# A change to a kernel

A Trainium2 kernel in raw Bass. Each change is traced through the code before it is run; then its result is given, and at the end why.

## The inputs

From the reference program:

~~~python
D_MODEL = 1024
BATCH = 1
SEQ = 512
DEPTH = 1
CHUNK = 64
Q_BLOCK = 128
ROPE_THETA = 10000.0
NORM_EPS = 1e-6
DA_HEADS = 8
DA_HEAD_DIM = 64
DA_V_DIM = 2 * DA_HEAD_DIM
DA_QK_WIDTH = DA_HEADS * 2 * DA_HEAD_DIM
DA_V_WIDTH = DA_HEADS * DA_V_DIM
ML_HEADS = 4
ML_INNER = 2 * D_MODEL
ML_HEAD_DIM = ML_INNER // ML_HEADS
ML_CONV = 4
ML_QKV_BLOCK = 4
MEM_LEN = 256
CA_HEADS = 4
CA_HEAD_DIM = D_MODEL // CA_HEADS
CA_WIDTH = CA_HEADS * CA_HEAD_DIM
N_BRANCH = 3
IN_SIZES = (DA_QK_WIDTH, DA_QK_WIDTH, DA_V_WIDTH, ML_INNER, ML_INNER, CA_WIDTH, N_BRANCH * D_MODEL)
IN_WIDTH = DA_QK_WIDTH * 2 + DA_V_WIDTH + ML_INNER * 2 + CA_WIDTH + N_BRANCH * D_MODEL
N_EXPERTS = 32
TOP_K = 4
D_FF = D_MODEL
SWIGLU_LIMIT = 7.0
SWIGLU_ALPHA = 1.702
kernel_name = 'hybrid_diffattn_mlstm_memxattn_moe_block'
~~~

The reference program's inputs, by name, type and shape:

~~~text
x: float32 [1, 512, 1024]
mem: float32 [1, 256, 1024]
attn_norm_g: float32 [1, 1024]
w_in: float32 [1, 1024, 11264]
b_gate: float32 [1, 3072]
da_q_norm_g: float32 [1, 64]
da_k_norm_g: float32 [1, 64]
da_lambda_q1: float32 [1, 64]
da_lambda_k1: float32 [1, 64]
da_lambda_q2: float32 [1, 64]
da_lambda_k2: float32 [1, 64]
da_subln_g: float32 [1, 128]
ml_conv_w: float32 [1, 4, 2048]
ml_conv_b: float32 [1, 2048]
ml_wq: float32 [1, 512, 4, 4]
ml_wk: float32 [1, 512, 4, 4]
ml_wv: float32 [1, 512, 4, 4]
ml_w_if: float32 [1, 6144, 8]
ml_b_if: float32 [1, 8]
ml_out_norm_g: float32 [1, 2048]
ml_skip: float32 [1, 2048]
mem_norm_g: float32 [1, 1024]
ca_w_kv: float32 [1, 1024, 2048]
ca_q_norm_g: float32 [1, 256]
ca_k_norm_g: float32 [1, 256]
w_branch_da: float32 [1, 1024, 1024]
w_branch_ml: float32 [1, 2048, 1024]
w_branch_ca: float32 [1, 1024, 1024]
w_out: float32 [1, 1024, 1024]
ffn_norm_g: float32 [1, 1024]
router_w: float32 [1, 1024, 32]
router_b: float32 [1, 32]
w_gate_up: float32 [1, 32, 1024, 2048]
b_gate_up: float32 [1, 32, 2048]
w_down: float32 [1, 32, 1024, 1024]
b_down: float32 [1, 32, 1024]
~~~

## The kernel

This version passes the check below. Parts that the changes do not touch are left out, as marked.

~~~python
import math
from contextlib import ExitStack
import numpy as np
import concourse.bass as bass
from concourse import mybir
F32 = mybir.dt.float32
I32 = mybir.dt.int32
R32 = mybir.dt.float32r
ALU = mybir.AluOpType
ACT = mybir.ActivationFunctionType
AX = mybir.AxisListType.X
ds = bass.ds
P = 128
D = 1024
S = 512
# ... lines 16 to 24 left out
NE, TOPK, FF = 32, 4, 1024
# ... lines 26 to 34 left out
NS = 64
# ... lines 36 to 39 left out
COLS = {}
def _cols(layout):
    at = 0
    for name, n in layout:
        COLS[name] = (at, n)
        at += n
    return at
# ... lines 47 to 59 left out
class Core:
    def __init__(self, nc, ctx, A):
        self.nc, self.ctx, self.A = nc, ctx, A
# ... lines 63 to 68 left out
        self.chains = {e: nc.alloc_semaphore(f"{e}_steps") for e in ("dve", "act", "pool")}
# ... lines 70 to 73 left out
    def rounded(self, name, t, n=None, at=0):
        n = n or int(np.prod(t.shape[1:]))
        return self.nc.alloc_sbuf_tensor_at(name, [P, n], R32, offset=self.base[t.name] + 4 * at)
    def place(self, name, n, at, dt=F32, parts=P):
        t = self.nc.alloc_sbuf_tensor_at(name, [parts, n], dt, offset=at)
        self.base[t.name] = at
        return t
    def sem(self, name):
        self.sems.append(self.nc.alloc_semaphore(name))
# ... lines 83 to 87 left out
    def col(self, name, i=0, n=1):
        at = COLS[name][0]
        return self.cols[:, at + i:at + i + n]
# ... lines 91 to 101 left out
def refill(K, sp, q, i):
    sp.dma_start(K.wraw[:, i, :], K.A["w_units"][ds(q * 4 + i, 1)].rearrange("o p n -> (o p) n")).then_inc(K.s_unit[i], 16)
# ... lines 104 to 111 left out
    nc, A = K.nc, K.A
# ... lines 113 to 119 left out
    K.s_prep_lo, K.s_tab = s_lo, s_tab
# ... lines 121 to 150 left out
    K.mem_scaled, K.mem_turned = mem_scaled, mem_turned
    K.mem_hi = lambda act, k: keep_hi(act, KT + k)
    K.mem_lo = lambda dve, k: keep_lo(dve, KT + k)
# ... lines 154 to 234 left out
def stage_da(K, ctx):
    nc, A = K.nc, K.A
    sb = lambda n, s: K.sb("da_" + n, s, ctx=ctx)
    slab, s_w = K.da_slab, K.s_daw
# ... lines 239 to 273 left out
    def _(sp):
        for i in range(4):
            refill(K, sp, 0, i)
        with sp.Fori(1, NH // 2) as hp:
            for par in range(2):
                sp.wait_ge(s_proj, (hp * 2 + (par - 1)) * TT)
                sp.dma_start(slab[par][:], A["w_qkv"][ds(hp * 2 + par, 1)].rearrange("o p k n -> (o p) k n")
                             ).then_inc(s_w[par], 16)
# ... lines 282 to 414 left out
    def _(act):
# ... lines 416 to 433 left out
        def keep_y(h):
            act.wait_ge(s_yT, START + h + 1)
            y = K.y_daT[:, h * S:(h + 1) * S] if isinstance(h, int) else K.y_daT[:, ds(h * S, S)]
# ... lines 437 to 444 left out
        def slab_hi(n, par, i):
            if i == 0:
                act.wait_ge(s_w[par], 16 if isinstance(n, int) else (n - par) * 8 + 16)
# ... lines 448 to 613 left out
def stage_ca(K, ctx):
    nc, A = K.nc, K.A
# ... lines 616 to 637 left out
    K.s_ca_x, K.s_ca_y, K.s_ca_yk = s_xu, s_y, s_yk
# ... lines 639 to 848 left out
    def _(dve):
# ... lines 850 to 882 left out
        def keep_y(n):
            for j in range(4):
                dve.wait_ge(s_y, 4 * n + j + 1)
                nc.vector.tensor_copy(K.y_caT[:, ds((4 * n + j) * S, S)], yb[j % 2][:]).then_inc(s_yk, 1)
# ... lines 887 to 914 left out
def stage_ml(K, ctx):
    nc, A = K.nc, K.A
# ... lines 917 to 962 left out
    at = {what: n for n, what in enumerate(order)}
    def user(u):
        u -= QX * 4
        return at[("x", u)] if u < NX else at[("z", (u - NX) // CT, (u - NX) % CT)]
# ... lines 967 to 972 left out
    K.s_ml_pjk, K.n_ml_pj, K.s_ml_y, K.s_ml_u = s_pjk, len(order), s_y, s_u
# ... lines 974 to 988 left out
    def _(pe):
        def slot(what):
            n = at[what]
# ... lines 992 to 1045 left out
        def scores(h, j):
            if j == 0:
                pe.wait_ge(s_pjk, at[("kq", h, CT - 1)] + 1)
# ... lines 1049 to 1140 left out
    def _(act):
        def took(what):
            if at[what] < AHEAD:
                return xb[at[what]][:]
            act.wait_ge(s_pj, at[what] + 1 - AHEAD)
            return pj[at[what] % 2][:]
# ... lines 1147 to 1230 left out
    def _(pool):
# ... lines 1232 to 1247 left out
        for h in range(MLH):
# ... lines 1249 to 1258 left out
            for c in range(CT if h + 1 < MLH else 2):
                pool.wait_ge(s_u, h * CT + c + 1)
                pool.wait_ge(s_pjk, at[("z", h, c)] + 1)
# ... lines 1262 to 1265 left out
    def _(dve):
# ... lines 1267 to 1374 left out
        dve.wait_ge(s_pjk, at[("z", MLH - 1, CT - 1)] + 1)
# ... lines 1376 to 1381 left out
def stage_mix(K, ctx):
    nc, A = K.nc, K.A
# ... lines 1384 to 1396 left out
    YDA, YCA, YML, MIX = 0, 8, 16, 32
    place = {YDA: (K.y_daT[:], K.rounded("mix_da_lo", K.y_daT), yH[:, 0:KT * S]),
             YCA: (K.y_caT[:], K.rounded("mix_ca_lo", K.y_caT), yH[:, KT * S:]),
             YML: (K.xcT[:], K.rounded("mix_ml_lo", K.xcT), yH[:]),
             MIX: (mixT[:], K.rounded("mix_lo_mix", mixT), mixH[:])}
    def tile_hi(kind, k):
        src, _, hi = place[kind]
        at = ds(k * S, S)
        nc.scalar.activation(hi[:, at], src[:, at], ACT.Copy).then_inc(s_acast, 1)
    def tile_lo(dve, kind, k):
        src, lo, hi = place[kind]
        at = ds(k * S, S)
        dve.wait_ge(s_acast, kind + k + 1)
        nc.vector.tensor_tensor(lo[:, at], src[:, at], hi[:, at].bitcast(F32),
# ... lines 1411 to 1413 left out
    wxh, wxl, wx = yH[:, 0:KT * S], place[YCA][1], K.y_caT[:]
    hn = K.place("rt_hn", TT * D, K.base[yH.name] + 4 * KT * S)[:].rearrange("p (t d) -> p t d", t=TT)
    r0 = K.base[K.xcT.name]
    rt = lambda name, at, n, dt=F32, parts=P: K.place("rt_" + name, n, r0 + 4 * at, dt, parts)
    hnT = [rt(f"hnT{i}", i * D, D) for i in range(2)]
    G = [rt(f"spots{h}", at, 8 * P, R32)[:].rearrange("p (k t r) -> p k t r", k=TOPK, t=2) for h, at in enumerate((4096, 0))]
# ... lines 1420 to 1425 left out
    K.combT, K.bdn = rt("combT", 4096, S, R32, 3 * NE), rt("bdn_split", 5120, D, R32, 3 * NE)
# ... lines 1427 to 1430 left out
    top, at8, names = (rt(n, 7040 + i * 32, TT * 8, dt)[:].rearrange("p (t m) -> p t m", t=TT) for i, (n, dt) in enumerate(
# ... lines 1432 to 1435 left out
    row, rowl, ex = (rt(n, 7856 + i * 16, 16)[:].rearrange("p (k t) -> p k t", k=TOPK)
                     for i, n in enumerate(("row", "rowl", "ex")))
    ss, rs, den, tokf = (rt(n, 7904 + i * 8, m) for i, (n, m) in enumerate(
        (("ss", TT), ("rs", TT), ("den", TT), ("tokf", TT))))
    cnt, nbk, off, lim = (rt(n, 7952 + i * 8, m, parts=NE) for i, (n, m) in enumerate(
# ... lines 1441 to 1443 left out
    keys, above, seated = (rt(n, 8056 + i * NE, NE, parts=NE) for i, n in enumerate(("keys", "above", "seated")))
    key, rank, less = (rt(n, 8152 + 8 * i, 1, parts=NE) for i, n in enumerate(("key", "rank", "less")))
    (s_wx, s_xhi, s_xlo, s_c, s_ss, s_rs, s_hn, s_hd, s_tr, s_trk, s_lg, s_ind, s_pos, s_ex, s_exd, s_rw, s_oh, s_li,
     s_first, s_nb, s_off, s_cb, s_cbT, s_b1, s_bh, s_mhi, s_mlo, s_seat, s_seated, s_rg, s_tk, s_ls, s_dh, s_dl, s_ch) = (K.sem("rt_" + n) for n in (
         "out_units", "out_units_hi", "out_units_lo", "const", "sumsq", "rstd", "hn", "hn_stored", "hnT", "hnT_kept",
         "logits", "chosen", "places", "shifted", "exp", "told", "spots", "listed", "first", "blocks", "offsets",
         "shares", "sharesT", "bias_up", "bias_hi", "moe_hi", "moe_lo", "seat", "seated", "router_gain", "told_tokens",
# ... lines 1451 to 1453 left out
    b_t = lambda a, n=2: a.unsqueeze(1).broadcast_to([P, n, NE])
    b_ke = lambda a: a.unsqueeze(3).broadcast_to([P, TOPK, 2, NE])
    H = [slice(2 * h, 2 * h + 2) for h in range(2)]
    wide4 = wide[:].rearrange("p (k t e) -> p k t e", k=TOPK, t=TT)
    share = K.rec[:].bitcast(F32).rearrange("p (t k f) -> p k t f", t=TT, k=TOPK)[:, :, :, 2]
    lb, pb = K.banks[0:3:2], K.banks[1:6:4]
    block = K.block
    @block.sync
    def _(sp):
        def pairs(q):
            for i in range(RING):
                sp.wait_ge(s_y if i % 2 else s_g, q * 2 + (i // 2 - 1))
                refill(K, sp, q + Q0, i)
        with sp.Fori(1, CA0 // RING + 1) as q:
            pairs(q)
        sp.wait_ge(s_y, KT)
        sp.dma_start(h1, A["x"].rearrange("(t p) d -> p t d", p=P)).then_inc(s_x, 16)
        with sp.Fori(CA0 // RING + 1, ML0 // RING + 1) as q:
            pairs(q)
        sp.wait_ge(s_y, 2 * KT)
        sp.dma_start(wx.rearrange("p (u n) -> p u n", u=4),
                     A["w_units"][4 * Q0 + OUT0 + 4:4 * Q0 + OUT0 + 8].rearrange("u p n -> p u n")).then_inc(s_wx, 16)
        with sp.Fori(0, 2) as it:
            for u in range(12):
                s = it * 4 + u // 3
                if u % 3 == 1:
                    sp.wait_ge(s_half, s + 1)
                else:
                    sp.wait_ge(s_y if u % 3 else s_g, s + (2 * KT + 1))
                refill(K, sp, *unit(it * 3 + (ML0 // RING + 1 + Q0), u))
        for dst, name in ((braw[0:NE, :], "b_gu"), (braw[NE:2 * NE, :], "b_gu"), (gf[:], "g_ffn"), (rw[:], "rw"),
                          (rbias[:], "rb"), (eb[:], "eb"), (tri[:], "tri"), (iota[:], "iota"),
                          (tokf[:], "tokf"), (lim[:], "lim"), (bdn[0:NE, :], "b_dn"), (bdn[NE:2 * NE, :], "b_dn"),
# ... lines 1487 to 1502 stand in the diff
            pe.wait_ge(K.s_wlo, q * 4 + (Q0 * 4 + i + 1))
            for k in range(KT):
                if ready is not None:
                    pe.wait_ge(s_asplit, ready + k + 1)
                w = slice(k * P, (k + 1) * P)
                x = slice((k0 + k) * S, (k0 + k + 1) * S)
                wl, xl = wlo[:, i, w], lo[:, x]
                nc.tensor.matmul(bank[:], whi[:, i, w], hi[:, x], start=(k0 + k == 0), stop=False)
                nc.tensor.matmul(bank[:], whi[:, i, w], xl, start=False, stop=False)
                mm = nc.tensor.matmul(bank[:], wl, hi[:, x], start=False, stop=(k0 + k == depth - 1))
            return mm
        def step(s, par, q, off, kind, depth, ready_y=None):
            pe.wait_ge(s_sg, START - 1 + s)
            mm = product(gb[par], *unit(q, off), xH, xL, 0, KT)
            mm.then_inc(s_g, 1)
            pe.wait_ge(s_m, START - 1 + s)
            _, lo, hi = place[kind]
            for n in range(depth // KT):
                r = None if ready_y is None or (depth > KT and n == 0) else ready_y + n * KT
                mm = product(yb[par], *unit(q, off + 1 + n), hi, lo, n * KT, depth, r)
                if n + 1 < depth // KT:
                    mm.then_inc(s_half, 1)
            mm.then_inc(s_y, 1)
        pe.wait_ge(K.s_ml_pjk, K.n_ml_pj)
        for i in range(2):
            step(i, i, 0, 2 * i, YDA, KT, YDA if i == 0 else None)
        with pe.Fori(1, KT // 2) as it:
            for i in range(2):
                step(it * 2 + i, i, it, 2 * i, YDA, KT)
        pe.wait_ge(s_asplit, YML)
        with pe.Fori(KT // 2, KT) as it:
            for i in range(2):
                step(it * 2 + i, i, it, 2 * i, YCA, KT)
# ... lines 1536 to 1540 left out
        def out(bank, t, j, wh, wl):
            for k in range(2):
                a = slice((2 * j + k) * S + t * P, (2 * j + k) * S + (t + 1) * P)
                w = slice(k * 512, (k + 1) * 512)
                ml = place[MIX][1][:, a]
# ... lines 1546 to 1639 left out
    def _(act):
        chain = Chain(act, K.chains["act"])
        def sigmoid(s, par, col):
            act.wait_ge(s_sg, START - 1 + s)
            chain(nc.scalar.activation(bg[par][:], K.col("b_gate", 0, 24)[:, ds(col, 1)], ACT.Copy))
# ... lines 1645 to 1658 left out
                    tile_hi(nxt, it * 2 + (i - 2 * first))
                    sigmoid(it * 2 + i, i, it * 2 + i)
                chain.restart()
        act.wait_ge(s_y, 2 * KT)
        for k in range(KT, 2 * KT):
            tile_hi(YML, k)
        with act.Fori(0, 2) as it:
            for i in range(4):
                for n in range(3):
                    unit_hi(K, act, *unit(it * 3 + (ML0 // RING + Q0), 3 * i + 2 + n))
                sigmoid(it * 4 + (2 * KT + i), i % 2, it * 4 + (2 * KT + i))
                act.wait_ge(s_add, START + KT + it * 4 + (i + 1))
                tile_hi(MIX, it * 4 + i)
            chain.restart()
        for g in range(2, 4):
            unit_hi(K, act, *unit(OUT0 // RING + Q0, g))
        act.wait_ge(s_y, 3 * KT)
        act.wait_ge(s_wx, 16)
        for u in range(4):
            w = slice(u * 1024, (u + 1) * 1024)
            nc.scalar.activation(wxh[:, w], wx[:, w], ACT.Copy).then_inc(s_xhi, 1)
        act.wait_ge(s_b1, 1)
        nc.scalar.activation(K.moe_bias[0:64, :], braw[:], ACT.Copy).then_inc(s_bh, 1)
        nc.scalar.activation(bdt[NE:2 * NE, :], bdn[NE:2 * NE, :], ACT.Copy).then_inc(s_dh, 1)
        for i in (0, 2):
            nc.scalar.activation(K.bdn[i * NE:(i + 1) * NE, :], bdn[i * NE:(i + 1) * NE, :], ACT.Copy)
        def keep_hnT(t):
            act.wait_ge(s_tr, t + 1)
            if t == 1:
                act.wait_ge(s_dl, 1)
            if t >= 2:
                act.wait_ge(s_lg, t - 1)
            for i in range(2):
# ... lines 1692 to 1698 stand in the diff
            act.wait_ge(s_h, TT + t + 1)
            nc.scalar.activation(hn[:, t, :], h1[:, t, :], ACT.Square, accum_out=ss[:, t:t + 1]).then_inc(s_ss, 1)
            if 0 < t < 3:
                keep_hnT(t - 1)
            if t < 3:
                moe_hi(t)
            if t == 2:
                keep_hnT(2)
        keep_hnT(3)
        for h in range(2):
            act.wait_ge(s_ex, h + 1)
            nc.scalar.activation(ex[:, :, H[h]], ex[:, :, H[h]], ACT.Exp).then_inc(s_exd, 1)
            if h == 0:
                moe_hi(3)
        act.wait_ge(s_cbT, 1)
        nc.scalar.activation(K.combT[:], K.banks[4][0:3 * NE, :], ACT.Copy).then_inc(s_ch, 1)
    @block.gpsimd
    def _(pool):
        for used in (s_sg, s_m, s_add):
            pool.sem_inc(used, START)
        chain = Chain(pool, K.chains["pool"])
        pool.wait_ge(s_m, START + 3 * KT)
        pool.wait_ge(s_add, START + 2 * KT)
        chain(nc.gpsimd.memset(K.moe_bias[64:P, :].bitcast(F32), 0.0))
        chain(nc.gpsimd.memset(K.moe_Xg[:], 0.0))
        pool.wait_ge(s_c, CONSTS)
        rw3 = rw[:].rearrange("p (k e) -> p k e", k=KT)
        nc.gpsimd.tensor_tensor(rw3, rw3, K.col("g_ffn", 0, KT).unsqueeze(2).broadcast_to([P, KT, NE]), ALU.mult).then_inc(s_rg, 1)
        nc.gpsimd.tensor_copy(K.moe_sel[0][:], K.moe_pick[:, 0:1].broadcast_to([P, P]))
        for t in range(TT):
            pool.wait_ge(s_ss, t + 1)
            rstd(pool, nc, chain, rs[:, t:t + 1], ss[:, t:t + 1], D, K.half[:, 0:1]).then_inc(s_rs, 1)
        pool.wait_ge(s_hd, 16 * TT)
        pool.wait_ge(s_first, 1)
        nc.gpsimd.indirect_dma_start(K.moe_Xg[:], None, K.hn_d, bass.IndirectOffsetOnAxis(ap=K.first[:, 0, 0:1], axis=0),
                                     bounds_check=S - 1, oob_is_err=False).then_inc(K.s_Xg, 16)
        pool.sem_inc(K.s_LG, 1)
# ... lines 1736 to 1743 left out
    def _(dve):
        chain = Chain(dve, K.chains["dve"])
        def combine(s, par, c, branch):
            dve.wait_ge(s_sg, START + 1 + s)
            dve.wait_ge(s_y, s + 1)
            cols = mixT[:, ds(c * S, S)]
# ... lines 1750 to 1785 left out
        def moe_lo(u):
            dve.wait_ge(s_mhi, u + 1)
            nc.vector.tensor_tensor(K.moe_lo[u][:], K.moe_raw[u][:], K.moe_hi[u][:].bitcast(F32),
# ... lines 1789 to 1844 left out
        for t in range(TT - 1):
            add(1, t)
            if t:
                moe_lo(t - 1)
# ... lines 1849 to 1869 left out
        nc.vector.scalar_tensor_tensor(keys[:], K.banks[2][0:NE, NE:2 * NE], 64.0, tie, ALU.mult, ALU.add)
        chain(nc.vector.tensor_copy(cnt[:], K.banks[2][0:NE, 0:1]))
        chain(nc.vector.scalar_tensor_tensor(key[:], cnt[:], 64.0, tiec, ALU.mult, ALU.add))
        chain(nc.vector.tensor_scalar(above[:], keys[:], key[:], None, ALU.is_gt))
        chain(nc.vector.tensor_reduce(rank[:], above[:], AX, ALU.add))
        nc.vector.tensor_scalar(seated[:], seat, rank[:], None, ALU.is_equal).then_inc(s_seat, 1)
        chain(nc.vector.tensor_scalar(less[:], rank[:], NBIG - 0.5, float(P - NS), ALU.is_gt, ALU.mult))
        nc.vector.tensor_scalar(K.orec[:].rearrange("p (b f) -> p b f", f=2)[:, :, 1], orow, less[:], None, ALU.subtract)
        chain(nc.vector.tensor_tensor(cnt[:], cnt[:], less[:], ALU.add))
        chain(nc.vector.tensor_tensor(lim[:], cnt[:].broadcast_to([NE, 3]), lim[:], ALU.is_gt))
        nc.vector.tensor_reduce(nbk[:], lim[:], AX, ALU.add).then_inc(s_nb, 1)
        chain(nc.vector.tensor_tensor(wide4, oh, b_k(b_t(eb[:], TT), TT), ALU.mult))
        chain(nc.vector.tensor_reduce(rowl, wide4, AX, ALU.add))
        chain(nc.vector.tensor_tensor(rowl, rowl, row, ALU.add))
        nc.vector.tensor_copy(K.idx[:], rowl.rearrange("p k t -> p (k t)"))
        dve.wait_ge(s_off, 1)
        chain(nc.vector.tensor_copy(off[:], K.banks[5][0:NE, 0:1]))
        chain(nc.vector.tensor_scalar(lim[:], lim[:], -float(FAR), float(FAR), ALU.mult, ALU.add))
        for b in range(3):
            chain(nc.vector.tensor_scalar(lim[:, b:b + 1], lim[:, b:b + 1], off[:], float(b), ALU.add, ALU.add))
        nc.vector.tensor_copy(K.nover[:], K.banks[5][0:1, 8:9])
        dve.wait_ge(s_seated, 1)
        nc.vector.tensor_copy(K.order[:], K.banks[6][0:1, 0:NE])
        dve.wait_ge(s_ls, 1)
        for j in range(2):
            nc.vector.tensor_copy(K.first[j * NS:(j + 1) * NS, :, 3].bitcast(F32), K.banks[7][0:NS, 0:NE])
        nc.vector.tensor_copy(into(2).bitcast(F32), K.banks[7][:, 0:NE]).then_inc(s_first, 1)
        dve.wait_ge(s_ch, 1)
        nc.vector.tensor_tensor(K.combT[2 * NE:3 * NE, :], K.banks[4][2 * NE:3 * NE, :], K.combT[2 * NE:3 * NE, :].bitcast(F32),
                                ALU.subtract)
        nc.vector.tensor_copy(K.oidx[:], lim[:])
        chain.restart()
@staged
def stage_moe(K, ctx):
# ... lines 1904 to 1910 stand in the diff
    aTh, aTl = K.place("moe_aTh", FF, b1, R32), K.place("moe_aTl", FF, b1 + 4 * FF, R32)
    aTs = K.place("moe_aTs", HF, b1)
    XTh = [K.place("moe_XTh0", KT * P, b1 + 8 * FF, R32), K.rounded("moe_XTh1", K.y_daT, KT * P, 0)]
    XTl = [K.place("moe_XTl0", KT * P, b1 + 12 * FF, R32), K.rounded("moe_XTl1", K.y_daT, KT * P, KT * P)]
    XTs = K.place("moe_XTs", KT * NS, K.base[K.y_daT.name])
    Xg, LG = K.moe_Xg, K.moe_LG
    sel = K.moe_sel
    h1 = K.h1.rearrange("p (t d) -> p t d", t=TT)
    LS, LO_list = (sb(n, [P, 4], I32) for n in ("LS", "LO"))
    share = LS[:].bitcast(F32)
    Hb, Yb, Tb = K.banks[0:4], K.banks[4:6], K.banks[6:8]
    UP, GATE = Hb[0:2], Hb[2:4]
    (s_hi, s_lo, s_use, s_LS, s_XT, s_XTh, s_XTl, s_sel, s_sg, s_cl, s_a, s_aT, s_aTh, s_aTl,
     s_ys, s_sc, s_LO, s_bd, s_h1) = (K.sem("moe_" + n) for n in (
         "unit_hi", "unit_lo", "unit_used", "list_late", "XT", "XT_hi", "XT_kept", "bias_row",
         "silu", "up_clipped", "a", "aT", "aT_hi", "aT_kept", "y", "scattered", "over_list", "bias_down", "h1"))
    CAPPED = ALPHA * LIMIT / (1.0 + math.exp(-ALPHA * LIMIT))
    DOWN = range(4, 8)
    B = 12 * NE + 4
    SPLITS = 12 * NBIG
    ORDER = (0, 1, 2, 3, 8, 9, 10, 11, 4, 5, 6, 7)
    BIG_LAST = NBIG - 1
    def count(n, pos):
        if isinstance(n, int) and n == NE:
            return 12 * NE + (pos - 4) + 1
        return n * 12 + (pos + 1)
    def nth(b, off):
        return b * 12 + off
# ... lines 1939 to 1948 stand in the diff
    def lo(dve, h, ring, pos):
        dve.wait_ge(s_hi, h + 1)
        nc.vector.tensor_tensor(LO[pos][:], RAW[pos][:], HI[ring][:].bitcast(F32), ALU.subtract).then_inc(s_lo, 1)
    def before(n, off):
        if off < 2:
            return count(n - 2, 10 + off)
        if off < 6:
            return count(n - 1, 4 + off - 2)
        if off < 10:
            return count(n, off - 6)
        return count(n, off - 2)
    def place(off):
        return (0, 1, 2, 3, 8, 9, 10, 11, 4, 5, 6, 7)[off]
    def big_hi(act, n, off):
        pos = place(off)
        free = None if isinstance(n, int) and n == 0 and off < 6 else before(n, off)
        hi(act, off % 6, pos, n * 16 + 16, free)
    def big_lo(dve, b, off):
        lo(dve, nth(b, off), off % 6, place(off))
    END = [(NE - 1, p, NE, f) for p, f in zip(range(0, 4), ((30, 2), (30, 3), (30, 8), (30, 9)))] + \
          [(NE - 1, p, NE - 1, f) for p, f in zip(range(4, 8), ((30, 10), (30, 11), (31, 0), (31, 1)))] + \
          [(NE - 1, p, NE, f) for p, f in zip(range(8, 12), ((31, 2), (31, 3), (31, 4), (31, 5)))] + \
          [(NE, p, NE, f) for p, f in zip(range(4, 8), ((31, 6), (31, 7), (31, 8), (31, 9)))]
    END0 = nth(BIG_LAST, 0) - 4
    def end_hi(act, i):
        _, pos, landings, free = END[i]
        hi(act, (END0 + i) % 6, pos, landings * 16, count(*free))
    def end_lo(dve, i):
        lo(dve, END0 + i, (END0 + i) % 6, END[i][1])
    def cut(kk, j):
        return slice(kk * FF + j * HF, kk * FF + (j + 1) * HF)
    def unit(pe, h, ring, pos, banks, xh, xl, k0, start, stop, step=1):
        pe.wait_ge(s_lo, h + 1)
        for kk in range(2):
            x = slice((k0 + kk) * P, (k0 + kk + 1) * P)
            for j in range(2):
                w = cut(kk, j)
                nc.tensor.matmul(banks[j][:], xh[:, x], HI[ring][:, w], start=start and kk == 0, stop=False)
                nc.tensor.matmul(banks[j][:], xh[:, x], LO[pos][:, w], start=False, stop=False)
                mm = nc.tensor.matmul(banks[j][:], xl[:, x], HI[ring][:, w], start=False, stop=stop and kk == 1)
        mm.then_inc(s_use, step)
# ... lines 1990 to 1996 stand in the diff
                                      stop=stop and kk == 1)
        mm.then_inc(s_use, 1)
    def xs_up(k):
        return XTs[:, k * NS:(k + 1) * NS]
    def xs_down(k):
        at = k % 4 * P + k // 4 * NS
        return aTs[:, at:at + NS]
    def bias(par, banks, j0):
        for j in range(2):
            nc.tensor.matmul(banks[j][:], sel[par][:], K.moe_bias[:, (j0 + j) * HF:(j0 + j + 1) * HF], start=True, stop=False)
    def small_bias(par, bank, j0):
        for j in range(2):
            nc.tensor.matmul(half(bank, j), sel[par][:, 0:NS].bitcast(F32),
                             K.moe_bias[:, (j0 + j) * HF:(j0 + j + 1) * HF].bitcast(F32), start=True, stop=False)
    def turn_x(pe, n):
        pe.wait_ge(s_Xg, n * 16 + 16)
        if not (isinstance(n, int) and n < 2):
            pe.wait_ge(s_ys, n * 2 - 2)
        for k in range(KT):
            mm = nc.tensor.transpose(Yb[k // 4][:, k % 4 * P:(k % 4 + 1) * P], Xg[:, k * P:(k + 1) * P], K.ident[:])
        mm.then_inc(s_XT, 1)
    def up_ready(pe, n):
        pe.wait_ge(s_XTl, n + 1)
        pe.wait_ge(s_sel, n + 1)
        if not (isinstance(n, int) and n == 0):
            pe.wait_ge(s_cl, n * 2)
    def gate_ready(pe, n):
        if not (isinstance(n, int) and n == 0):
            pe.wait_ge(s_sg, n * 2)
    def bias_down(pe, t):
        for n in range(2):
            if t:
                pe.wait_ge(s_h1, t * 2 + n - 1)
# ... lines 2030 to 2036 left out
    def first_unit(pe):
# ... lines 2038 to 2042 left out
        for w in (HI[0], LO[0]):
# ... lines 2044 to 2047 left out
        for kk in range(2):
            for j in range(2):
                mm = nc.tensor.matmul(UP[j][:], XTl[0][:, x[kk]], HI[0][:, cut(kk, j)], start=False, stop=False)
# ... lines 2051 to 2082 left out
    def silu(act, n, h, step=1):
# ... lines 2084 to 2086 left out
        nc.scalar.activation(sg[:, h * HF:(h + 1) * HF], GATE[h][:], ACT.Silu, scale=ALPHA).then_inc(s_sg, step)
    def clip(dve, n, h, step=1):
# ... lines 2089 to 2091 left out
        nc.vector.tensor_scalar(um[:, h * HF:(h + 1) * HF], UP[h][:], 1.0 - LIMIT, 1.0 + LIMIT, ALU.max,
                                ALU.min).then_inc(s_cl, step)
    def swiglu(dve, n, h, step=1):
        cols = slice(h * HF, (h + 1) * HF)
# ... lines 2096 to 2100 left out
    def keep_a_hi(act, n, h):
# ... lines 2102 to 2104 left out
        nc.scalar.activation(aTh[:, h * HF:(h + 1) * HF], Tb[h][:], ACT.Copy, scale=1.0 / ALPHA).then_inc(s_aTh, 1)
    def keep_a_lo(dve, b, h):
        dve.wait_ge(s_aTh, b * 2 + (h + 1))
        cols = slice(h * HF, (h + 1) * HF)
# ... lines 2109 to 2131 left out
    def fetch(pool, n, entries, small=0):
        rows = NS if small else P
        if not (isinstance(n, int) and n == 0):
            hold(K, pool, s_XT, n)
        entry(pool, LG, s_LG, n, entries)
        nc.gpsimd.indirect_dma_start(Xg[0:rows, :], None, K.hn_d,
                                     bass.IndirectOffsetOnAxis(ap=LG[0:rows, 0:1], axis=0),
                                     bounds_check=S - 1, oob_is_err=False).then_inc(s_Xg, 16)
    def bias_row(pool, n, par, e, free, small=0):
        rows = NS if small else P
        if free is not None:
            hold(K, pool, s_use, free)
        nc.gpsimd.tensor_copy(sel[par][:, 0:rows], K.moe_pick[:, ds(e, 1)].broadcast_to([P, rows])).then_inc(s_sel, 1)
    def late(pool, n, entries, small=0):
        rows = NS if small else P
        if not (isinstance(n, int) and n == 0):
            hold(K, pool, s_sc, n * 16)
        entry(pool, LS, s_LS, n, entries)
        hold(K, pool, s_ys, n * 2 + 2)
        nc.gpsimd.indirect_dma_start(A["out"], bass.IndirectOffsetOnAxis(ap=LS[0:rows, 0:1], axis=0), y[0:rows, :], None,
                                     bounds_check=S - 1, oob_is_err=False, compute_op=ALU.add).then_inc(s_sc, 16)
    def overflow(eng, body, ready=None):
        count_ = eng.value_load(K.nover[0:1, 0:1], min_val=0, max_val=OVER)
        with eng.If(count_ > 0):
            if ready is not None:
                ready()
            with eng.Fori(0, OVER) as i:
                body(i, NE + i)
    def pairs(eng, small, big):
        with eng.Fori(0, PAIRS - 1) as it:
            small(it * 2 + 1, it)
            big(it * 2 + 2, it + 1, False)
        small(NE - 3, PAIRS - 1)
        big(NE - 2, PAIRS, True)
    with nc.Block(no_gpsimd_drain=True) as block:
        @block.sync
# ... lines 2168 to 2174 stand in the diff
                    load(sp, here if pos in DOWN else ahead, pos)
                    if first and pos == 3:
                        sp.wait_ge(s_h1, 2 * TT)
                        sp.dma_start(A["out"].rearrange("(t p) d -> p t d", p=P), h1).then_inc(K.s_acc, 16)
            refill(0, True)
# ... lines 2180 to 2192 stand in the diff
        @block.tensor
        def _(pe):
            def big_part(n, b, first, banks, par):
                for p in range(4):
                    unit(pe, nth(b, first + p), (first + p) % 6, place(first + p), banks, XTh[par], XTl[par], 2 * p,
                         False, p == 3)
                    yield p
            def small_part(n, first, bank):
                for p in range(4):
                    small_unit(pe, first + p, n * 16 + 16, bank, xs_up, 2 * p, False, p == 3)
                    yield p
            def small(n, it):
                up_ready(pe, n)
                small_bias(1, UP[0], 0)
                for p in small_part(n, 0, UP[0]):
                    if p == 1:
                        turn_a(pe, n - 1, 0)
                        turn_a(pe, n - 1, 1)
                for p in range(4):
                    if p % 2 == 0:
                        down_ready(pe, n - 1, p // 2)
                    unit(pe, nth(it, 8 + p), (8 + p) % 6, 4 + p, Yb, aTh, aTl, 2 * p, p == 0, p == 3)
                gate_ready(pe, n)
                small_bias(1, GATE[0], 2)
                for p in small_part(n, 8, GATE[0]):
                    if p == 1:
                        turn_x(pe, n + 1)
            def big(n, b, last):
                up_ready(pe, n)
                bias(0, UP, 0)
                for p in big_part(n, b, 0, UP, 0):
                    if p == 1:
                        turn_a(pe, n - 1, 0, 2)
                down_ready(pe, n - 1, 1)
# ... lines 2227 to 2289 left out
        def _(act):
# ... lines 2291 to 2344 left out
            def item(i, n):
                base = i * 12 + B
                def item_hi(q):
                    hi(act, q % 6, ORDER[q], n * 16 + 16, base + (q - 5 if q >= 6 else 0))
# ... lines 2349 to 2351 left out
                for h in range(2):
                    act.wait_ge(s_use, base + 8)
                    act.wait_ge(s_a, START + n * 2)
                    nc.scalar.activation(sg[:, h * HF:(h + 1) * HF], GATE[h][:], ACT.Silu, scale=ALPHA).then_inc(s_sg, 1)
                for h in range(2):
                    act.wait_ge(s_aT, START + n * 2 + (h + 1))
                    act.wait_ge(s_use, base)
                    nc.scalar.activation(aTh[:, h * HF:(h + 1) * HF], Tb[h][:], ACT.Copy, scale=1.0 / ALPHA).then_inc(s_aTh, 1)
# ... lines 2360 to 2368 left out
        def _(pool):
# ... lines 2370 to 2374 left out
            listed = lambda e: K.first[:, ds(e, 1), :]
# ... lines 2376 to 2409 left out
            def item(i, n):
                e = pool.value_load(K.over_sb[0:1, ds(i * 2, 1)], min_val=0, max_val=NE - 1)
                row = pool.value_load(K.over_sb[0:1, ds(i * 2 + 1, 1)], min_val=0, max_val=NE * CAP)
                pool.dma_start(LO_list[:], K.lists[ds(row, P), :]).then_inc(s_LO, 16)
# ... lines 2414 to 2420 left out
        def _(dve):
# ... lines 2422 to 2480 left out
            def item(i, n):
                base = SPLITS + i * 12
                keep_x_lo(dve, i + NBIG, 0)
                for q in range(4):
                    lo(dve, base + q, q % 6, ORDER[q])
                for h in range(2):
                    dve.wait_ge(s_use, i * 12 + (B + 4))
                    dve.wait_ge(s_a, START + n * 2)
                    nc.vector.tensor_scalar(um[:, h * HF:(h + 1) * HF], UP[h][:], 1.0 - LIMIT, 1.0 + LIMIT, ALU.max,
                                            ALU.min).then_inc(s_cl, 1)
                for q in range(4, 8):
                    lo(dve, base + q, q % 6, ORDER[q])
# ... lines 2493 to 2496 left out
                for q in range(8, 12):
                    lo(dve, base + q, q % 6, ORDER[q])
            overflow(dve, item)
def program(nc, A):
    with ExitStack() as ctx:
        K = Core(nc, ctx, A)
        K.half = K.sb("half", [P, 16])
        K.ones = K.sb("ones", [P, P])
        K.lamv = K.sb("lamv", [P, 8])
        K.over_sb, K.nover = K.sb("over_sb", [1, OVER * 2], I32), K.sb("nover", [1, 1], I32)
        K.first = K.sb("first", [P, NE, 4], I32)
        K.s_lam = K.sem("lambda")
        K.held = nc.alloc_semaphore("pool_waits")
        K.lists = nc.dram_tensor("lists", [LROWS, 4], I32, kind="Internal").ap()
        K.over = nc.dram_tensor("over", [OVER, 2], I32, kind="Internal").ap()
        K.hn_d = nc.dram_tensor("hn_d", [S, D], F32, kind="Internal").ap()
        K.y_daT = K.sb("y_daT", [P, NH * S])
        K.h1 = K.y_daT[:]
        K.order = K.sb("order", [1, NE], I32)
        K.rec, K.orec = K.sb("rec", [P, 16 * 4], I32), K.sb("orec", [NE, 3 * 2], I32)
        K.idx, K.oidx, K.moe_LG = K.sb("idx", [P, 16], I32), K.sb("oidx", [NE, 3], I32), K.sb("moe_LG", [P, 4], I32)
        K.yda_d = nc.dram_tensor("yda_d", [P, NH * S], F32, kind="Internal").ap()
        with ExitStack() as c0:
# ... lines 2520 to 2522 left out
            K.wraw = wraw[:].rearrange("p (u n) -> p u n", u=4)
            K.wlo = K.rounded("unit_lo", wraw)[:].rearrange("p (u n) -> p u n", u=4)
            K.s_unit = [nc.alloc_semaphore(f"unit{i}") for i in range(4)]
            K.mlcols, K.s_mlcols = K.place("mlcols", MLH * 28, K.base[K.first.name]), nc.alloc_semaphore("ml_cols")
            K.s_whi, K.s_wlo, K.s_yda = (nc.alloc_semaphore(n) for n in ("unit_hi", "unit_lo", "y_da_back"))
            with ExitStack() as c1:
                K.memH, K.memL = (K.sb(n, [P, KT, M], R32, ctx=c1) for n in ("memH", "memL"))
                with ExitStack() as c2:
                    K.da_slab = [K.sb(f"da_slab{i}", [P, KT, 384], ctx=c2) for i in range(2)]
                    K.da_shi = [K.sb(f"da_slab_hi{i}", [P, KT, 384], R32, ctx=c2) for i in range(2)]
                    K.s_daw = [nc.alloc_semaphore(f"da_slab{i}") for i in range(2)]
                    K.rope = K.sb("rope", [P, TT, 64], ctx=c2)
                    K.dag = K.sb("dag", [P, 2, 64], ctx=c2)
                    K.lam = K.sb("lam", [P, 4, DH], ctx=c2)
                    K.ropeC = K.sb("ropeC", [P, TT, 2, 64], ctx=c2)
                    K.ropeS = K.sb("ropeS", [P, TT, 2, 64], ctx=c2)
                    K.da_slo = [K.rounded(f"da_slab_lo{i}", K.da_slab[i]) for i in range(2)]
                    K.s_slab_hi, K.s_slab_lo = K.sem("da_slab_hi"), K.sem("da_slab_lo")
                    K.early = c2
                    with nc.Block(no_gpsimd_drain=True) as K.block:
                        stage_prep(K)
                        stage_da(K)
                K.forget_sems()
                shared = ExitStack()
                K.block = shared.enter_context(nc.Block(no_gpsimd_drain=True))
                stage_ca(K)
            K.xcT = K.sb("xcT", [P, 16 * S], ctx=c0)
            stage_ml(K)
            K.yH, K.mixH = K.sb("yH", [P, 16 * S], R32, ctx=c0), K.sb("mixH", [P, KT * S], R32, ctx=c0)
            K.mixT, K.sg = K.sb("mixT", [P, KT * S], ctx=c0), [K.sb(f"mix_sg{i}", [P, S], ctx=c0) for i in range(2)]
            K.mix_tmp, _ = K.sb("mix_tmp", [P, S], ctx=c0), K.sb("behind_tmp", [P, 2 * FF - S], ctx=c0)
            K.moe_bias, K.moe_pick = K.place("moe_bias", 2 * FF, K.base[K.mix_tmp.name], R32), K.sb("moe_pick", [P, NE], ctx=c0)
            K.moe_sel = [K.sb(f"moe_sel{i}", [P, P], R32, ctx=c0) for i in range(2)]
# ... lines 2556 to 2567 stand in the diff
            shared.close()
            K.forget_sems()
            stage_moe(K)
def layouts(x, mem, attn_norm_g, w_in, b_gate, da_q_norm_g, da_k_norm_g, da_lambda_q1, da_lambda_k1,
            da_lambda_q2, da_lambda_k2, da_subln_g, ml_conv_w, ml_conv_b, ml_wq, ml_wk, ml_wv, ml_w_if,
            ml_b_if, ml_out_norm_g, ml_skip, mem_norm_g, ca_w_kv, ca_q_norm_g, ca_k_norm_g, w_branch_da,
            w_branch_ml, w_branch_ca, w_out, ffn_norm_g, router_w, router_b, w_gate_up, b_gate_up, w_down,
            b_down):
    def col(a):
        return np.asarray(a).reshape(-1, P).T
    def slabs(w, n):
        w = np.asarray(w)
        return np.ascontiguousarray(w.reshape(w.shape[0] // P, P, -1, n).transpose(2, 1, 0, 3))
    w = np.asarray(w_in)[0]
    q, k, v, mx, mz, cq, gt = np.split(w, np.cumsum([D, D, D, MLI, MLI, D]), axis=1)
    out = {"x": np.asarray(x)[0], "mem": np.asarray(mem)[0]}
    out["cols"] = np.concatenate([
        col(attn_norm_g[0]), col(mem_norm_g[0]), col(da_subln_g[0]), col(ca_q_norm_g[0]), col(ca_k_norm_g[0]),
        col(b_gate[0]).reshape(P, 3, KT)[:, [0, 2, 1]].reshape(P, 24), col(ffn_norm_g[0])], axis=1)
    out["ident"] = np.eye(P, dtype=np.float32)
    half = DH // 2
    inv = np.float32(10000.0) ** (-(np.arange(half, dtype=np.float32) * np.float32(2.0 / DH)))
    ang = np.arange(S, dtype=np.float32)[:, None] * inv[None, :]
    rope = np.concatenate([np.cos(ang), np.sin(ang)], axis=1).astype(np.float32)
    out["rope"] = rope.reshape(TT, P, 64).transpose(1, 0, 2)
    rep = lambda a: np.broadcast_to(np.asarray(a), (P,) + np.asarray(a).shape)
    out["dag"] = np.stack([rep(da_q_norm_g[0]), rep(da_k_norm_g[0])], axis=1)
    out["lam"] = np.stack([rep(a[0]) for a in (da_lambda_q1, da_lambda_q2, da_lambda_k1, da_lambda_k2)], axis=1)
    qs, ks, vs = slabs(q, P), slabs(k, P), slabs(v, P)
    out["w_qkv"] = np.concatenate([qs, ks, vs], axis=3)
    kv = np.asarray(ca_w_kv)[0]
    pieces = lambda w: slabs(w, 512).reshape(2, P, 4, 2 * 512).transpose(0, 2, 1, 3)
    units = [np.stack([pieces(kv[:, :D]), pieces(cq), pieces(kv[:, D:])], axis=1).reshape(-1, P, KT * P),
             slabs(mx, P).reshape(-1, P, KT * P), slabs(mz, P).reshape(-1, P, KT * P)]
    wb = np.stack([np.asarray(a)[0].reshape(16, 32, 4, 4) for a in (ml_wq, ml_wk, ml_wv)])
    out["w_blocks"] = wb.reshape(3, 16, P, 4).transpose(2, 0, 1, 3)
# ... lines 2604 to 2606 left out
    full = full.reshape(3, 16, P, P)
    out["blocks_qk"] = full[0:2].transpose(3, 0, 1, 2)
    out["blocks_v"] = full[2].transpose(1, 0, 2)
    wi = np.asarray(ml_w_if)[0].reshape(3, 16, 32, 4, 8)
    wi = np.broadcast_to(wi[:, :, :, None], (3, 16, 32, 4, 4, 8)).reshape(3, 16, P, 4, 8)
# ... lines 2612 to 2618 left out
    out["mlcols"] = mc.reshape(P, 7, 4, 4).transpose(0, 2, 1, 3).reshape(P, MLH * 28)
    gs = slabs(gt, P).reshape(3, KT, P, KT, P)
    for g, w in ((0, w_branch_da), (2, w_branch_ca), (1, w_branch_ml)):
        b = slabs(w[0], P)
        b = b.reshape(KT, P, -1, KT, P).transpose(0, 2, 1, 3, 4)
        units.append(np.concatenate([gs[g][:, None], b], axis=1).reshape(-1, P, KT * P))
    units.append(slabs(w_out[0], 512).reshape(2, P, 4, 2, 512).transpose(0, 2, 1, 3, 4).reshape(8, P, KT * P))
    out["w_units"] = np.concatenate(units)
    out["g_ffn"], out["rb"] = rep(ffn_norm_g[0]), rep(router_b[0])
    out["rw"] = np.asarray(router_w)[0].reshape(KT, P, NE).transpose(1, 0, 2).reshape(P, KT * NE)
    out["eb"] = rep((np.arange(NE) * CAP).astype(np.float32))
    out["tri"] = np.triu(np.ones((P, P), np.float32), 1)
    tok = np.arange(S, dtype=np.int32).reshape(TT, P).T
    rec = np.zeros((P, TT, TOPK, 4), np.int32)
    rec[..., 0] = tok[:, :, None]
    rec[..., 1] = tok[:, :, None]
    out["rec"] = rec.reshape(P, TT * TOPK * 4)
    out["tokf"] = tok.astype(np.float32)
    out["iota"] = rep(np.arange(P, dtype=np.float32))
    orec = np.zeros((NE, 3, 2), np.int32)
    orec[..., 0] = np.arange(NE)[:, None]
    orec[..., 1] = np.arange(NE)[:, None] * CAP + P * np.arange(1, 4)
    out["orec"] = orec.reshape(NE, 6)
    out["ove"] = np.tile(np.array([[0, NE * CAP]], np.int32), (OVER, 1))
    seats = np.empty(NE, np.float32)
    seats[[i for i in range(NE) if not KINDS_OF[i]] + [i for i in range(NE) if KINDS_OF[i]]] = np.arange(NE)
    ties = NE - 1 - np.arange(NE) + (1 << 20) * (np.arange(NE) == 0)
    sort = np.zeros((NE, 2 * NE + 5), np.float32)
    sort[:, 0:NE], sort[:, NE:2 * NE], sort[:, 64], sort[:, 65] = ties, seats, ties, np.arange(NE)
    sort[:, 66:69] = np.arange(NE)[:, None] * CAP + P * np.arange(1, 4)
    out["sort"] = sort
    out["lim"] = np.tile(np.array([[P, 2 * P, 3 * P]], np.float32), (NE, 1))
    HF = FF // 2
    gu = np.asarray(w_gate_up)[0].reshape(NE, 4, 2, P, 2, FF)
    dn = np.asarray(w_down)[0].reshape(NE, 4, 2, P, D)
# ... lines 2654 to 2660 stand in the diff
    pick[np.arange(2 * NE), np.arange(2 * NE) % NE] = 1.0
    out["pick"] = pick
    fill = np.zeros((LROWS, 4), np.int32)
    fill[:, 0] = FAR
    out["fill"] = fill.reshape(P, LROWS // P * 4)
    return {k: np.ascontiguousarray(a) for k, a in out.items()}
def kernel(**inputs):
    import concourse.bacc as bacc
    from concourse.bass_utils import run_bass_kernel_spmd
    nc = bacc.Bacc("TRN2", target_bir_lowering=False, num_devices=1)
    arrays = {"in_" + n: a for n, a in layouts(**inputs).items()}
    A = {n[3:]: nc.dram_tensor(n, a.shape, mybir.dt.from_np(a.dtype), kind="ExternalInput").ap()
         for n, a in arrays.items()}
    A["out"] = nc.dram_tensor("out", (S, D), F32, kind="ExternalOutput").ap()
    program(nc, A)
    r = run_bass_kernel_spmd(nc, [arrays], core_ids=[0])
    return r.results[0]["out"].reshape(1, S, D)
~~~

## The check

Each version is built for the chip and then run in the instruction-level simulator with its race detector on. The run must end, and the outputs must be finite and agree with the reference within bounds. A version can fail by a data race, a semaphore race, a deadlock, NaN or inf, wrong values, a read of memory that it has not written, or a refusal by the build. The simulator fills memory that was never written with NaN and refuses most reads of bytes that still belong to an earlier tile.

## Change 1, to the kernel above

~~~diff
--- before.py
+++ after.py
@@ -1487,16 +1487,16 @@
                           (bdn[2 * NE:3 * NE, :], "b_dn"), (K.rec[:], "rec"),
                           (K.orec[:], "orec"), (K.moe_pick[:], "pick"), (sort[:], "sort")):
             sp.dma_start(dst, A[name]).then_inc(s_c, 16)
-        for u in range(4):
-            sp.dma_start(K.moe_raw[u][:], A["w_moe"][u]).then_inc(K.s_moew[u], 16)
+        for u in range(2):
+            sp.dma_start(K.moe_two[u][:], A["w_moe"][u]).then_inc(K.s_moew[u], 16)
         sp.dma_start(K.lists.rearrange("(p r) f -> p (r f)", p=P), A["fill"]).then_inc(K.s_fill, 16)
         sp.dma_start(K.over, A["ove"]).then_inc(K.s_fill, 16)
         for t in range(TT):
             sp.wait_ge(s_hn, t + 1)
             sp.dma_start(K.hn_d[t * P:(t + 1) * P, :], hn[:, t, :]).then_inc(s_hd, 16)
-        for u in (8, 9, 10, 11, 4, 5, 6, 7):
+        for u in (4, 5, 2, 3):
             sp.wait_ge(s_o, 2 * TT)
-            sp.dma_start(K.moe_raw[u][:], A["w_moe"][u]).then_inc(K.s_moew[u], 16)
+            sp.dma_start(K.moe_two[u][:], A["w_moe"][u]).then_inc(K.s_moew[u], 16)
     @block.tensor
     def _(pe):
         def product(bank, q, i, hi, lo, k0, depth, ready=None):
@@ -1692,7 +1692,7 @@
                 op = nc.scalar.activation(hnT[t % 2][:, i * 512:(i + 1) * 512], K.banks[4 + t % 2 * 2 + i][:], ACT.Copy)
             op.then_inc(s_trk, 1)
         def moe_hi(u):
-            act.wait_ge(K.s_moew[u], 16)
+            act.wait_ge(K.s_moew[u // 2], 16)
             act.wait_ge(s_o, TT)
             nc.scalar.activation(K.moe_hi[u][:], K.moe_raw[u][:], ACT.Copy).then_inc(s_mhi, 1)
         for t in range(TT):
@@ -1904,7 +1904,7 @@
     nc, A = K.nc, K.A
     sb = lambda n, s, dt=F32: K.sb("moe_" + n, s, dt, ctx=ctx)
     HF, U = FF // 2, 4 * (FF // 2)
-    RAW, LO, HI, s_w, s_LG, s_Xg = K.moe_raw, K.moe_lo, K.moe_hi, K.s_moew, K.s_LG, K.s_Xg
+    RAW, TWO, LO, HI, s_w, s_LG, s_Xg = K.moe_raw, K.moe_two, K.moe_lo, K.moe_hi, K.s_moew, K.s_LG, K.s_Xg
     b0, b1 = K.base[K.xcT.name] + 4 * 2 * U, K.base[K.yH.name] + 4 * KT * S
     a, y = K.place("moe_a", FF, b0), K.place("moe_y", D, b0 + 4 * FF)
     um, sg = K.place("moe_um", FF, b0 + 8 * FF), K.place("moe_sg", FF, b0 + 12 * FF)
@@ -1939,10 +1939,10 @@
     def expert(eng, n):
         return eng.value_load(K.order[0:1, ds(n, 1)], min_val=0, max_val=NE - 1)
     def load(sp, e, pos):
-        sp.dma_start(RAW[pos][:], A["w_moe"][ds(e * 12 + pos, 1)].rearrange("o p n -> (o p) n")
-                     ).then_inc(s_w[pos], 16)
+        sp.dma_start(TWO[pos // 2][:], A["w_moe"][ds(e * 6 + pos // 2, 1)].rearrange("o p n -> (o p) n")
+                     ).then_inc(s_w[pos // 2], 16)
     def hi(act, ring, pos, arrived, free):
-        act.wait_ge(s_w[pos], arrived)
+        act.wait_ge(s_w[pos // 2], arrived)
         if free is not None:
             act.wait_ge(s_use, free)
         nc.scalar.activation(HI[ring][:], RAW[pos][:], ACT.Copy).then_inc(s_hi, 1)
@@ -1990,7 +1990,7 @@
     def half(bank, j):
         return bank[j * NS:(j + 1) * NS, :]
     def small_unit(pe, pos, arrived, bank, xs, k0, start, stop):
-        pe.wait_ge(s_w[pos], arrived)
+        pe.wait_ge(s_w[pos // 2], arrived)
         for kk in range(2):
             for j in range(2):
                 mm = nc.tensor.matmul(half(bank, j), xs(k0 + kk), RAW[pos][:, cut(kk, j)], start=start and kk == 0,
@@ -2168,7 +2168,7 @@
         def _(sp):
             def refill(n, first=False):
                 here, ahead = None if first else expert(sp, n), expert(sp, n + 1)
-                for pos in range(12):
+                for pos in range(1, 12, 2):
                     if first and pos in DOWN:
                         continue
                     sp.wait_ge(s_use, count(n, pos))
@@ -2180,13 +2180,13 @@
             with sp.Fori(1, NE - 1) as n:
                 refill(n)
             here = expert(sp, NE - 1)
-            for pos in DOWN:
+            for pos in DOWN[1::2]:
                 sp.wait_ge(s_use, count(NE - 1, pos))
                 load(sp, here, pos)
             def item(i, n):
                 e = sp.value_load(K.over_sb[0:1, ds(i * 2, 1)], min_val=0, max_val=NE - 1)
                 sp.wait_ge(s_use, i * 12 + B)
-                for pos in ORDER:
+                for pos in ORDER[0::2]:
                     load(sp, e, pos)
             overflow(sp, item, lambda: sp.wait_ge(K.s_ov, 20 * 16))
             sp.wait_ge(s_sc, 16 * NE)
@@ -2556,12 +2556,13 @@
             U = 4 * (FF // 2)
             homes = [K.base[K.xnH.name] + 4 * U * j for j in range(4)] + [K.base[K.mixH.name] + 4 * U * j for j in range(4)] + \
                     [K.base[K.y_caT.name] + 4 * U * j for j in range(2)] + [K.base[K.yH.name] + 4 * U * j for j in range(2)]
-            K.moe_raw = [K.place(f"moe_raw{j}", U, at) for j, at in enumerate(homes)]
-            K.moe_lo = [K.rounded(f"moe_lo{j}", K.moe_raw[j]) for j in range(12)]
+            K.moe_two = [K.place(f"moe_two{j}", 2 * U, at) for j, at in enumerate(homes[0::2])]
+            K.moe_raw = [K.moe_two[j // 2][:, j % 2 * U:(j % 2 + 1) * U] for j in range(12)]
+            K.moe_lo = [K.rounded(f"moe_lo{j}", K.moe_two[j // 2], U, j % 2 * U) for j in range(12)]
             homes = [K.base[wraw.name] + 4 * U * j for j in range(4)] + [K.base[K.xcT.name] + 4 * U * j for j in range(2)]
             K.moe_hi = [K.place(f"moe_hi{j}", U, at, R32) for j, at in enumerate(homes)]
             K.moe_Xg = K.place("moe_Xg", D, K.base[K.sg[0].name])
-            K.s_moew = [nc.alloc_semaphore(f"moe_unit{j}") for j in range(12)]
+            K.s_moew = [nc.alloc_semaphore(f"moe_two{j}") for j in range(6)]
             K.s_acc, K.s_fill, K.s_ov, K.s_LG, K.s_Xg = (nc.alloc_semaphore(n) for n in (
                 "moe_acc", "lists_empty", "over_listed", "moe_list", "moe_gathered"))
             stage_mix(K)
@@ -2654,7 +2655,7 @@
     moe = np.empty((NE, 3, 4, P, 2, FF), np.float32)
     for i, w in enumerate((gu[..., 1, :], dn, gu[..., 0, :])):
         moe[:, i] = w.transpose(0, 1, 3, 2, 4)
-    out["w_moe"] = moe.reshape(NE * 12, P, 4 * HF)
+    out["w_moe"] = moe.reshape(NE * 6, 2, P, 4 * HF).transpose(0, 2, 1, 3).reshape(NE * 6, P, 8 * HF)
     out["b_gu"] = np.asarray(b_gate_up)[0].reshape(NE, 2, FF)[:, ::-1].reshape(NE, 2 * FF)
     out["b_dn"] = np.asarray(b_down)[0]
     pick = np.zeros((P, NE), np.float32)
~~~

### Trace

1. The diff, in order.
   - Mix-stage sync: four loads into `moe_raw[0..3]` become two into `moe_two[0..1]`; eight late loads become `(4, 5, 2, 3)`.
   - `moe_hi` waits on `K.s_moew[u // 2]`.
   - `stage_moe` takes the name `TWO`; `load` writes `TWO[pos // 2]` from row `e * 6 + pos // 2`; `hi` and `small_unit` wait on `s_w[pos // 2]`.
   - `refill` runs pos 1, 3, 5, 7, 9, 11; the tail runs `DOWN[1::2]`; the overflow item runs `ORDER[0::2]`.
   - The allocation makes six tensors of 2U, twelve raw slices, twelve lo aliases and six semaphores.
   - `w_moe` becomes [NE*6, P, 8*HF].

2. Are the paired homes adjacent? U = 4 * 512 = 2048 elements, or 8192 bytes. `homes[0::2]` gives xnH+0, xnH+16384, mixH+0, mixH+16384, y_caT+0 and yH+0. Each former odd home was its even home + 8192. A tensor of 4096 elements (16384 bytes) therefore covers exactly the former pair. y_caT's use as `wx` is four units of 1024 elements, also 16384 bytes. On yH, pair 5 ends at 4 * KT * S = 16384, where `hn` begins, so it does not reach into `hn`. No bytes are added.

3. Aliases: `moe_raw[j]` is `moe_two[j // 2][:, j % 2 * U:(j % 2 + 1) * U]`. For j = 5 that is tensor 2, columns 2048 to 4095, at mixH + 8192, the old home. `K.rounded(name, moe_two[j // 2], U, j % 2 * U)` adds 4 * 2048 = 8192 for odd j, so LO and RAW name the same bytes. `rounded` looks up `self.base[t.name]`, which `place` fills for `moe_two`. The raw entries are now access patterns, and the printed uses only slice them: `[:]` and `[:, cut(kk, j)]`. No printed line asks for their name. They remain fp32 SBUF operands for ACT, DVE and PE.

4. Could the semaphore names `moe_two{j}` collide with the tensor names? The kernel already has both a tensor and a semaphore called `da_slab{i}`, so the two kinds of name coexist.

5. Host layout: `moe` flattens to unit index e*12+pos of [P, 2048]. `reshape(NE * 6, 2, P, 2048).transpose(0, 2, 1, 3)` puts, for pair e*6+q and partition p, unit 2q first and unit 2q+1 second. The final width is 8 * 512 = 4096, the tile's width. For pos 9 of expert 31 the row is 190 and the second half is unit 381 = 31*12+9. The largest row is 191 of 192. Values and bounds agree.

6. Mix loads: `w_moe[u]` for u = 0..5 is expert 0, and `ties` forces expert 0 first in the order. Pairs 0 and 1 go to xnH+0 and xnH+16384 at the same place in the queue as before. Pairs 4, 5, 2, 3 wait for `s_o` at 2*TT, as did 8 to 11 and 4 to 7. Could an even half land on bytes still in use? Both halves had the same wait before, so the footprint released is the same. `moe_hi(0..3)` needs 16 on semaphores 0, 0, 1, 1; the Trainium skill (DMA page) says only the full 16 means all data landed, and each semaphore has one transfer in flight here.

7. Steady refill: the use order per iteration n is up(n) 0..3, down(n-1) 4..7, gate(n) 8..11, and `count(n, pos)` = 12n+pos+1. For n = 1, the reload of pair 0 waits for 14, which is the use of pos 1; pos 0 gave 13. Pair 2 waits for 18, pair 5 for 24. Is the even half finished when the odd half's count arrives? The increment rides on `mm.then_inc(s_use, step)`, and the skill's TensorE page states that matmuls start and complete in program order. A big unit's matmuls also wait for `s_lo`, which waits for `s_hi`, so the ACT read and the in-place DVE write of each half are behind the use. The write into RAW is ordered behind all three engines.

8. First and last trips. In `refill(0, True)`, 5 and 7 are skipped, and 1, 3, 9, 11 load expert order[1]; pos 3 is still visited, so the `A["out"]` store and its `s_acc` increment remain. Down pairs then get expert n in n = 1..30 and expert 31 from `DOWN[1::2]` = 5, 7. Every pair receives 32 landings: the mix load, then 31 more. Waits of `n * 16 + 16` and `landings * 16` up to 512 are met with unchanged constants.

9. Can waiting for the odd use create a cycle? The even half of the next expert now arrives after the odd use of the present one. In `small`, between p = 0 and p = 1 of the up or gate part nothing but `small_unit` runs; `turn_a` and `turn_x` come after p = 1. Positions 2 and 3 are adjacent too. In its down part `down_ready` stands before p = 0 and p = 2, that is before 4 and 6, never inside a pair. The unit for pos 5 waits for `s_lo`, made from hi off 9 of the same big expert, older in ACT's sequence than any hi for the next. So no printed ACT wait on a next-expert even half precedes work needed by the present odd half.

10. Big trip, n = 2: hi off 8 (pos 4) needs the pair 2 landing issued at count(2, 5) = 30, where it was 29. The use at 30 is the small expert 1's down unit, read from RAW with `small_unit`, which needs no hi. The PE lines around it are left out, as are the ACT positions; the printed waits give no edge back from that hi to this use.

11. Ending: END pos 4 with landings 31 depends on count(30, 5), and its ring waits for count(30, 10), which is later. Pos 4 with landings 32 depends on count(31, 5) while its ring waits for (31, 6). Pos 6 depends on (31, 7), ring (31, 8). Pos 0 depends on (30, 1), ring (30, 2); pos 2 on (30, 3), ring (30, 8); pos 8 on (30, 9), ring (31, 2). In every case the ring wait already implies the use that releases the load.

12. Can shared semaphores be met by the wrong increment? Pos 0 and pos 1 wait for one value of `s_w[0]`; the next increment to it needs the use of pos 1, which follows both waits through ACT, DVE and PE, or through PE directly for a small expert. No wait can see a mixture of two transfers.

13. Overflow: `ORDER[0::2]` = 0, 2, 8, 10, 4, 6, pairs 0, 1, 4, 5, 2, 3, each once. All wait for `i * 12 + B`, B = 388, when every use of the previous work is done. The item's hi waits for `(NE + i) * 16 + 16`, matched by one load per pair per item.

14. Weighing: storage, layout, counts and release points agree. The riskiest new access is the pair load over the even half, closed by `sp.wait_ge(s_use, count(n, pos))` at odd pos. What stays open is the left-out ACT and PE interleave for the down pair in a big trip, a small deadlock risk. The forecast is a pass.

Verdict before the run: it passes the check (chance of passing: 91 in 100).

### Result

The version passed the check.

## Why change 1 passed

A near version read memory that it had not written, or went out of bounds:

~~~text
RuntimeError: Attempt to read data for sbuf tensor moe_raw0_5658 (id: 124) accessed memory that's potentially conflicting with
  - moe_two0_5670 (line 78, 
~~~

From that version to this one:

~~~diff
--- before.py
+++ after.py
@@ -2557,7 +2557,7 @@
             homes = [K.base[K.xnH.name] + 4 * U * j for j in range(4)] + [K.base[K.mixH.name] + 4 * U * j for j in range(4)] + \
                     [K.base[K.y_caT.name] + 4 * U * j for j in range(2)] + [K.base[K.yH.name] + 4 * U * j for j in range(2)]
-            K.moe_raw = [K.place(f"moe_raw{j}", U, at) for j, at in enumerate(homes)]
             K.moe_two = [K.place(f"moe_two{j}", 2 * U, at) for j, at in enumerate(homes[0::2])]
-            K.moe_lo = [K.rounded(f"moe_lo{j}", K.moe_raw[j]) for j in range(12)]
+            K.moe_raw = [K.moe_two[j // 2][:, j % 2 * U:(j % 2 + 1) * U] for j in range(12)]
+            K.moe_lo = [K.rounded(f"moe_lo{j}", K.moe_two[j // 2], U, j % 2 * U) for j in range(12)]
             homes = [K.base[wraw.name] + 4 * U * j for j in range(4)] + [K.base[K.xcT.name] + 4 * U * j for j in range(2)]
             K.moe_hi = [K.place(f"moe_hi{j}", U, at, R32) for j, at in enumerate(homes)]
~~~

The easiest place to break was the name under which the wide loads' bytes are read. Each DMA writes `K.moe_two[u][:]` or `TWO[pos // 2][:]`, while `hi`, `lo`, `small_unit`, `moe_hi` and `moe_lo` read `RAW[pos]` or `K.moe_raw[u]`. The line that keeps this right is `K.moe_raw = [K.moe_two[j // 2][:, j % 2 * U:(j % 2 + 1) * U] for j in range(12)]`: a read is then a slice of the very tensor that was written.

The near version placed `moe_raw{j}` as separate tensors at the same addresses. Its message says that a read for `moe_raw0` met memory potentially conflicting with `moe_two0`; the address was right, the owner was not. The rule comes from the message and the stated check: the simulator refuses most reads under one tensor of bytes last written under another. `moe_lo` may stay a separate alias, because DVE writes it under that name before PE reads it.

The other risk is the even half being overwritten early. `for pos in range(1, 12, 2)` with `sp.wait_ge(s_use, count(n, pos))` waits for the odd unit: 14 for pair 0 at n = 1, after the even unit's 13. The Trainium skill (TensorE page) has matmuls complete in program order. One load per pair per expert gives 32 landings, matching the waits up to 512.

The trace in hindsight. The forecast was right. Steps 7 and 8 decided it: the release counts 14, 18 and 24 and the 32 landings per pair recount correctly, as do row 190 and B = 388. 

Step 3 covers the line that matters, making RAW a slice of `moe_two`, but treats it as address and operand arithmetic; it does not ask whether the simulator accepts a read under another tensor's name, the fault of the near version.

Steps 9 and 10 rested partly on left-out ACT and PE lines. The result settles the deadlock doubt of steps 10 and 14 for the simulator; the chip was not run.

To carry over. When several loads are merged into one wider tensor over the same addresses, check that each reader slices the tensor that the DMA writes instead of a separately placed alias, and that the reload waits for the last use of every part.
